# A change to a kernel

A Trainium2 kernel in raw Bass. Each change is traced through the code before it is run; then its result is given, and at the end why.

## The inputs

From the reference program:

~~~python
D_MODEL = 1024
BATCH = 1
SEQ = 2048
DEPTH = 2
DEC_BATCH = 8
DEC_SEQ = 4
PAST_LEN = 4096
PAGE_SIZE = 128
N_MIXERS = 2
N_A = (DEPTH + 1) // 2
N_B = DEPTH // 2
D_PLE = 256
EPS = 1e-6
D_RNN = D_MODEL
N_LRU_BLOCKS = 8
LRU_BLOCK = D_RNN // N_LRU_BLOCKS
CONV_W = 4
LRU_C = 8.0
HEAD_DIM = 64
N_HEADS = D_MODEL // HEAD_DIM
N_KV = N_HEADS // 4
GROUP = N_HEADS // N_KV
Q_W = N_HEADS * HEAD_DIM
KV_W = N_KV * HEAD_DIM
D_ATT = Q_W
WINDOW = 128
BLOCK = 128
ALIBI_MAX = 8.0
NEG_INF = -1e30
kernel_name = 'hybrid_rglru_swa_sink_decoder_step'
_drawn_inputs = setup_inputs
def setup_inputs(seed: int = 0) -> dict:
    key = jax.random.key(seed)
    ks = jax.random.split(key, 26)
    def nrm(k, shape, scale):
        return jax.random.normal(k, shape, jnp.float32) * scale
    a0 = jax.random.uniform(ks[20], (N_A, D_RNN), jnp.float32, 0.9, 0.999)
    s0 = a0 ** (1.0 / LRU_C)
    return {
        'x_prompt': nrm(ks[0], (BATCH, SEQ, D_MODEL), 1.0),
        'x_sample': nrm(ks[1], (DEC_BATCH, DEC_SEQ, D_MODEL), 1.0),
        'p_prompt': nrm(ks[2], (DEPTH, BATCH, SEQ, D_PLE), 1.0),
        'p_sample': nrm(ks[3], (DEPTH, DEC_BATCH, DEC_SEQ, D_PLE), 1.0),
        'state_lru_h': nrm(ks[4], (N_A, DEC_BATCH, D_RNN), 0.5),
        'state_conv': nrm(ks[5], (N_A, DEC_BATCH, CONV_W - 1, D_RNN), 1.0),
        'cache_k': nrm(ks[6], (N_B, DEC_BATCH, WINDOW, N_KV, HEAD_DIM), 1.0),
        'cache_v': nrm(ks[7], (N_B, DEC_BATCH, WINDOW, N_KV, HEAD_DIM), 1.0),
        'norm_g': 1.0 + nrm(ks[8], (DEPTH, D_MODEL), 0.02),
        'final_norm_g': 1.0 + nrm(ks[9], (D_MODEL,), 0.02),
        'ple_norm_g': 1.0 + nrm(ks[10], (DEPTH, D_MODEL), 0.02),
        'w_ple_gate': nrm(ks[11], (DEPTH, D_MODEL, D_MODEL), D_MODEL ** -0.5),
        'w_ple_proj': nrm(ks[12], (DEPTH, D_PLE, D_MODEL), D_PLE ** -0.5),
        'w_in_a': nrm(ks[13], (N_A, D_MODEL, 2 * D_RNN), D_MODEL ** -0.5),
        'conv_w_a': nrm(ks[14], (N_A, CONV_W, D_RNN), CONV_W ** -0.5),
        'conv_b_a': nrm(ks[15], (N_A, D_RNN), 0.01),
        'w_rgate': nrm(ks[16], (N_A, N_LRU_BLOCKS, LRU_BLOCK, LRU_BLOCK), LRU_BLOCK ** -0.5),
        'b_rgate': nrm(ks[17], (N_A, D_RNN), 0.01),
        'w_igate': nrm(ks[18], (N_A, N_LRU_BLOCKS, LRU_BLOCK, LRU_BLOCK), LRU_BLOCK ** -0.5),
        'b_igate': nrm(ks[19], (N_A, D_RNN), 0.01),
        'lru_lambda': jnp.log(s0) - jnp.log1p(-s0),
        'w_out_a': nrm(ks[21], (N_A, D_RNN, D_MODEL), D_RNN ** -0.5),
        'w_in_b': nrm(ks[22], (N_B, D_MODEL, Q_W + 2 * KV_W + D_ATT), D_MODEL ** -0.5),
        'sinks': nrm(ks[23], (N_B, N_HEADS), 0.5),
        'w_out_b': nrm(ks[24], (N_B, D_ATT, D_MODEL), D_ATT ** -0.5),
    }
def setup_inputs(seed=0):
    import zlib
    import numpy as np
    out = dict(_drawn_inputs(seed))
    spreads = {}
    factors = {'final_norm_g': 8.11, 'ple_norm_g': 29.313, 'b_rgate': 8.0, 'b_igate': 8.0, 'sinks': 7.054}
    for name, (base, spread) in spreads.items():
        noise = np.random.default_rng([zlib.crc32(name.encode()), seed]).standard_normal(out[name].shape)
        drawn = base * np.exp(spread * noise) if base else spread * noise
        out[name] = jnp.asarray(drawn.astype(out[name].dtype))
    for name, factor in factors.items():
        out[name] = (out[name] * factor).astype(out[name].dtype)
    return out
~~~

## The kernel

This version passes the check below. Parts that the changes do not touch are left out, as marked.

~~~python
from contextlib import ExitStack
import concourse.bass as bass
from concourse import mybir
F32 = mybir.dt.float32
F32R = mybir.dt.float32r
ALU = mybir.AluOpType
ACT = mybir.ActivationFunctionType
AX_X = mybir.AxisListType.X
D = 1024
KT = D // 128
SEQ = 2048
GROUPS = 4
TP = SEQ // GROUPS
NSEQ, ST = 8, 4
SG = NSEQ // GROUPS
TS = SG * ST
T = TP + TS
C = T // 2
TB = C - TS
TAPS = 4
PREV = TAPS - 1
SEG = PREV + ST
PAD = 2
FLAT = TP + PAD + SG * SEG
XBW = FLAT + PREV
S0 = TP + PAD
NH, HD, NKV = 16, 64, 4
WIN = 128
BLK = 128
NB = TP // BLK
NU = NB * NKV
SW = WIN + ST
EPS = 1e-6
MASKED = 1e33
ORDER = [("X", 0), ("X", 1), ("X", 2)]
# ... lines 36 to 47 left out
G1 = len(ORDER)
ORDER += [("g", m) for m in range(KT)]
O1 = len(ORDER)
ORDER += [("o", m) for m in range(KT)]
Z1 = len(ORDER)
for _m in range(KT):
# ... lines 54 to 61 stand in the diff
_turn = 0
for _b in ORDER:
# ... lines 64 to 75 left out
V_G0, V_G1, V_P0, V_P1, V_FIN = 0, 8, 16, 24, 32
V_CW, V_CB, V_BR, V_BI, V_LAM, V_SINK, V_SINKS = 40, 72, 80, 88, 96, 104, 120
# ... lines 78 to 84 stand in the diff
        self.per, self.head, self.step = per, head, step
    def at(self, g, n):
        if isinstance(g, tuple):
            g, n = g[0], n + g[1] * self.per
        assert (isinstance(g, int) and g) or self.head + n > 0
        return g * (self.per * self.step) + (self.head + n) * self.step
def build(nc, A):
    ctx = ExitStack()
    with ctx:
# ... lines 94 to 97 left out
        def sb(name, shape, dt=F32):
            n = 4
            for s in shape:
                n *= s
            off = place[0]
            place[0] += (n + 31) // 32 * 32
            return sb_at(name, shape, dt, off)
        H = sb("resid", [KT, T])
        a_at = place[0]
        Ahi = sb("a_hi", [KT, T], F32R)
        Alo = sb("a_lo", [KT, T], F32R)
        Bhi = sb("b_hi", [KT, T], F32R)
        Blo = sb("b_lo", [KT, T], F32R)
        Q = sb_at("q", [KT, T], F32, a_at)
        LR = sb("lru_or_o", [4, FLAT])
# ... lines 113 to 118 left out
        VN = sb_at("vs_new", [SG, NKV * HD], F32, p_at + 8 * 2 * SG * SW + 4 * SG * NKV * HD)
# ... lines 120 to 123 left out
        WRI = sb("w_ri", [2 * KT, 128])
# ... lines 125 to 134 left out
        SC = sb_at("scores", [3, 4, 2 * BLK], F32, t_at)
        PT = sb_at("probs_t", [2, 4 * BLK], F32, t_at + 12288)
        VT = sb_at("v_t", [2, T], F32, t_at)
        PS_ = sb_at("p_stage", [2, T], F32, t_at)
# ... lines 139 to 145 stand in the diff
        ACC = sb("square_sum", [T])
        ACCN = sb("square_sum_in0", [T])
        DIST = sb("dist", [2 * BLK])
# ... lines 149 to 151 left out
        ONE = sb("ones", [128])
        VEC = sb("vec", [NVEC])
# ... lines 154 to 156 left out
        OS = sb("os", [KT, TS])
# ... lines 158 to 169 left out
        PSUM = ctx.enter_context(nc.psum_tensor("psum", [128, 8, 512], F32))
# ... lines 171 to 174 left out
        def samples(ap):
            return ap.rearrange("p (s t) -> p s t", t=ST)
        def segments(ap):
            return ap.rearrange("p (s w) -> p s w", w=SEG)
        def stage(name, per, head=0, step=1):
            return Stage(nc, ctx, name, per, head, step)
# ... lines 181 to 184 left out
        w_in = [stage(f"w_in{i}", NBLK // STAGE, step=16) for i in range(STAGE)]
# ... lines 186 to 200 left out
        hi = {o: stage(o + "_hi", KT) for o in ops}
        lo = {o: stage(o + "_lo", KT) for o in ops}
        p_hi, p_lo = stage("p_hi_done", 2), stage("p_lo_done", 2)
        norms = ("in0", "fin", "pl0", "in1", "pl1")
        squared = {o: stage("sq_" + o, KT) for o in norms}
        added = {o: stage("add_" + o, KT - 1, head=int(o == "fin")) for o in norms}
        ms_done = stage("ms_done", NORMS)
        root_done = stage("root_done", NORMS)
        h_new = {o: stage("h_" + o, KT) for o in ("in1", "fin")}
        y_fin = stage("y_fin", KT)
        xc_done = stage("xc_done", KT)
        ri_done = stage("ri_done", KT)
# ... lines 213 to 216 left out
        lru_done = stage("lru_done", KT)
        tanh_done = stage("tanh_done", 4 * KT)
        y_val = {o: stage(o + "_val", KT) for o in ("y0", "y1")}
# ... lines 220 to 226 left out
        p_ready = stage("p_ready", NU + 1)
        t_done = stage("t_done", NU + 1)
# ... lines 229 to 234 stand in the diff
        act_chain = stage("act_chain", ACT_CHAIN)
        block = ctx.enter_context(nc.Block())
        @block.sync
        def _(sp):
            def load_weights(g, j):
                if not (isinstance(g, int) and j < STAGE):
                    sp.wait_ge(w_lo.sem, w_lo.at(g, j - STAGE + 1))
                c, s = j % NBLK, j % STAGE
                if is_small(c):
                    n = KT * (ORDER[c][0] == "p") + ORDER[c][1]
                    sp.dma_start(WS[:, s, 0:2, :], A["w_small"][n]).then_inc(w_in[s].sem, 16)
                else:
                    n = sum(not is_small(x) for x in range(c))
                    sp.dma_start(WS[:, s, :, :], A["w_big"][n]).then_inc(w_in[s].sem, 16)
# ... lines 249 to 257 left out
            def load_x(g, k, group):
                if k >= 2 or not isinstance(g, int):
                    sp.wait_ge(lo["in0"].sem, lo["in0"].at(g, k - 1))
                sp.dma_start(XS[:, k % 2, :], group_of(A["x"], group)[:, k, :]).then_inc(x_in[k % 2].sem, 16)
            load_x(0, 0, 0)
            load_x(0, 1, 0)
# ... lines 264 to 277 stand in the diff
                    if c == 11:
# ... lines 279 to 306 left out
                        sp.dma_start(vo[WIN - ST:], VN[0:ST]).then_inc(kv_out.sem, 16)
# ... lines 308 to 315 stand in the diff
            sp.dma_start(A["h_out"], HC[:]).then_inc(end_out.sem, 16)
            sp.dma_start(A["conv_out"], CC[:]).then_inc(end_out.sem, 16)
            sp.dma_start(A["k_out"], K[:, :, 0:BLK]).then_inc(end_out.sem, 16)
            sp.dma_start(A["v_out"], V[:, 0, :]).then_inc(end_out.sem, 16)
            sp.wait_ge(end_out.sem, 5 * 16)
# ... lines 321 to 328 stand in the diff
                n = 2 if is_small(j) else KT
                pool.wait_ge(w_hi.sem, w_hi.at(g, j + 1))
                nc.gpsimd.tensor_tensor(WL[:, j % RING, 0:n, :], WS[:, j % STAGE, 0:n, :],
                                        WH[:, j % RING, 0:n, :].bitcast(F32), ALU.subtract).then_inc(w_lo.sem, 1)
            def add_square(g, o, k):
                acc = ACCN if o == "in0" else ACC
                slot = {"fin": 0, "in0": 1}.get(o, k % 2)
                pool.wait_ge(squared[o].sem, squared[o].at(g, k + 1))
# ... lines 337 to 368 stand in the diff
            def link(g, ins):
                chain[0] += 1
                ins.then_inc(act_chain.sem, 1)
                act.wait_ge(act_chain.sem, act_chain.at(g, chain[0]))
            def split_high(g, j):
                act.wait_ge(w_in[j % STAGE].sem, w_in[j % STAGE].at(g, j // STAGE + 1))
                if not (isinstance(g, int) and j < RING):
                    act.wait_ge(proj_done.sem, proj_done.at(g, j - RING + 1))
                n = 2 if is_small(j) else KT
                nc.scalar.activation(WH[:, j % RING, 0:n, :], WS[:, j % STAGE, 0:n, :], ACT.Copy).then_inc(w_hi.sem, 1)
# ... lines 379 to 387 left out
            def x_tile(g, k):
                act.wait_ge(x_in[k % 2].sem, x_in[k % 2].at(g, k // 2 + 1))
                square(g, "in0", k, XS[:, k % 2, :])
                scaled_high(g, "in0", k, Ahi[:, k, :], XS[:, k % 2, :], V_G0 + k)
            def root(g, n, banks, dst):
# ... lines 393 to 401 stand in the diff
                    act.wait_ge(lru_done.sem, lru_done.at(g, n))
# ... lines 403 to 410 left out
                link(g, nc.scalar.activation(AA[:], TR[:], ACT.Exp, scale=C1[:, 0, n:n + 1], bias=C1[:, 0, n:n + 1]))
                nc.scalar.activation(TR[:], AA[:], ACT.Square).then_inc(decay_done.sem, 1)
# ... lines 413 to 421 stand in the diff
                for i in range(4):
                    nc.scalar.activation(sc[:, i, 0:width], sc[:, i, 0:width], ACT.Exp, bias=NM[:, s, i:i + 1],
                                         accum_out=DEN[:, s, i:i + 1])
                nc.scalar.activation(ES[:, s, :], ES[:, s, :], ACT.Exp).then_inc(exp_done.sem, 1)
            act.wait_ge(consts_in.sem, 6 * 16)
            act.wait_ge(dve_setup.sem, 2)
# ... lines 428 to 455 stand in the diff
                        square(g, o, m, H[:, m, :])
                        scaled_high(g, o, m, dst[:, m, :], H[:, m, :], V_P + m)
                        if m == 6:
# ... lines 459 to 462 left out
                            nc.scalar.activation(Phi[:], PS_[:], ACT.Copy).then_inc(p_hi.sem, 1)
# ... lines 464 to 472 stand in the diff
                        scaled_high(g, "in1", m, Bhi[:, m, :], H[:, m, :], V_G1 + m)
                    if kind == "p":
                        act.wait_ge(h_new["fin"].sem, h_new["fin"].at(g, m + 1))
                        square(g, "fin", m, H[:, m, :])
                    if c in (Q1 + 1, Q1 + 2):
# ... lines 478 to 481 left out
                        nc.scalar.activation(VN[0:ST, :, t * 128:(t + 1) * 128],
# ... lines 483 to 514 stand in the diff
                                 bias=EPT[:, 0:1]).then_inc(root_done.sem, 1)
        @block.vector
        def _(dve):
            v = nc.vector
            chain = [0]
            def link(g, ins):
                chain[0] += 1
                ins.then_inc(dve_chain.sem, 1)
                dve.wait_ge(dve_chain.sem, dve_chain.at(g, chain[0]))
            def product(g, c):
                dve.wait_ge(proj_done.sem, proj_done.at(g, c + 1))
            def low(g, o, k, dst_lo, dst_hi, src, col):
# ... lines 527 to 536 stand in the diff
            def conv(g, n, p):
                xb = XB[:, n % 2, :]
                product(g, AT["X", n])
                seg = segments(xb[:, S0 + PREV:])
                if n == 0:
                    dve.wait_ge(state_in.sem, state_in.at(g, 2))
                v.tensor_copy(seg[:, :, 0:PREV], CST[:, n])
                v.tensor_copy(xb[:, 0:PREV], CC[:, n])
                v.tensor_tensor(xb[:, PREV:PREV + C], PSUM[:, 2 * p, 0:C], RN[:, 0:C], ALU.mult)
                v.tensor_tensor(xb[:, PREV + C:PREV + TP], PSUM[:, 2 * p + 1, 0:TB], RN[:, C:TP], ALU.mult)
                v.tensor_tensor(seg[:, :, PREV:], samples(PSUM[:, 2 * p + 1, TB:C]), samples(RN[:, TP:T]),
                                ALU.mult).then_inc(proj_free.sem, 1)
                dve.wait_ge(proj_free.sem, proj_free.at(g, AT["X", n] + 1))
# ... lines 550 to 561 left out
            def recur(g, n):
                dve.wait_ge(decay_done.sem, decay_done.at(g, n + 1))
                v.scalar_tensor_tensor(TR[:], TR[:], 1.0, TH[:], ALU.add, ALU.mult).then_inc(q2_done.sem, 1)
                dve.wait_ge(xc_done.sem, xc_done.at(g, n + 1))
                v.scalar_tensor_tensor(TI[:], TI[:], 1.0, XC[:, n % 2, :], ALU.add, ALU.mult)
                link(g, v.memset(segments(AA[:, S0:])[:, :, PREV - 1], 0.0))
# ... lines 568 to 573 stand in the diff
            def half_gate(g, c, slot, r):
# ... lines 575 to 583 stand in the diff
                product(g, c + 1)
                v.scalar_tensor_tensor(halves(GH[:, s, :]), halves(TG[:, s, :]), 1.0, pair(3), ALU.add,
                                       ALU.mult).then_inc(proj_free.sem, 1)
# ... lines 587 to 610 left out
            def divide(g, ev, sc, width):
# ... lines 612 to 614 left out
                link(g, v.reciprocal(DEN[:, s, :], DEN[:, s, :]))
# ... lines 616 to 626 stand in the diff
                ins.then_inc(dve_setup.sem, 1)
# ... lines 628 to 650 left out
            for n in range(FREE_HEAD):
# ... lines 652 to 657 stand in the diff
                link(g, v.memset(XB[:, :, PREV + TP:PREV + S0], 0.0))
                for c in range(NBLK):
# ... lines 660 to 685 stand in the diff
                    if kind in "Oo":
# ... lines 687 to 694 left out
                        if m == KT - 1:
# ... lines 696 to 698 left out
                            v.tensor_tensor(Plo[:], PS_[:], Phi[:].bitcast(F32), ALU.subtract).then_inc(p_lo.sem, 1)
                    if kind in "Zz":
                        i = (KT if kind == "Z" else 3 * KT) + m
                        if m == 0:
                            inverse(g, N_PL0 if kind == "Z" else N_PL1, R[:])
# ... lines 704 to 716 stand in the diff
# ... lines 717 to 727 left out
                    if kind == "q":
# ... lines 729 to 731 left out
                        if m == KT - 1:
                            dve.wait_ge(proj_free.sem, proj_free.at(g, c + 1))
                            for s in range(SG):
                                ins = v.tensor_copy(
                                    QS[:, s, :, 0:2 * ST].rearrange("p k (j t) -> p k j t", t=ST),
# ... lines 737 to 743 stand in the diff
                                        ALU.add).then_inc(s_read.sem, 1)
                        dve.wait_ge(s_read.sem, s_read.at(g, 1))
# ... lines 746 to 766 stand in the diff
                        v.tensor_copy(DIST0[:], DIST[:]).then_inc(carry_done.sem, 1)
                assert chain[0] == DVE_CHAIN, chain[0]
            chain[0] = 0
            dve.wait_ge(root_done.sem, root_done.at(GROUPS, 1))
            link(GROUPS, v.reciprocal(R[:], R[:]))
            for k in range(KT):
                final(GROUPS, k)
        @block.tensor
        def _(pe):
            def project(g, c, hi_t, lo_t, ready, k0=0, k1=None):
# ... lines 777 to 782 left out
                for k in range(k0, k1):
                    if ready is not None:
                        pe.wait_ge(ready.sem, ready.at(g, k + 1))
                    for n, (w, x) in enumerate(((WH, hi_t), (WH, lo_t), (WL, hi_t))):
                        for a in range(2):
                            ins = nc.tensor.matmul(PSUM[:, 2 * p + a, 0:C], w[:, s, k, :], x[:, k, a * C:(a + 1) * C],
                                                   start=(k == 0 and n == 0), stop=(k == nk - 1 and n == 2))
                if k1 == nk:
                    ins.then_inc(proj_done.sem, 1)
            def mean_square(g, o, acc, roots):
                pe.wait_ge(added[o].sem, added[o].at(g, KT - 1))
                if roots:
                    pe.wait_ge(root_done.sem, root_done.at(g, roots))
                for a in range(2):
                    ins = nc.tensor.matmul(PSUM[:, 4 + a, 0:C], ONE[:], acc[:, a * C:(a + 1) * C], start=True, stop=True)
                ins.then_inc(ms_done.sem, 1)
            def final_sum(g):
                pe.wait_ge(added["fin"].sem, added["fin"].at(g, 0))
                pe.wait_ge(proj_free.sem, proj_free.at(g, 0))
                for a in range(2):
                    ins = nc.tensor.matmul(PSUM[:, 6 + a, 0:C], ONE[:], ACC[:, a * C:(a + 1) * C], start=True, stop=True)
                ins.then_inc(ms_done.sem, 1)
# ... lines 805 to 830 left out
            def unit_scores(g, u):
                kv, b = divmod(u, NB)
                pe.wait_ge(s_read.sem, s_read.at(g, u + 1))
                for j in range(2):
                    for par in range(2):
                        h0 = 64 * par
                        keys = K if key_half(kv, par) else KX
                        ins = nc.tensor.matmul(PSUM[:, 4 + par, j * 2 * BLK:(j + 1) * 2 * BLK],
                                               Q[h0:h0 + 64, 2 * kv + j, b * BLK:(b + 1) * BLK],
                                               keys[h0:h0 + 64, kv // 2, b * BLK:(b + 2) * BLK], start=True, stop=True)
                ins.then_inc(s_done.sem, 1)
# ... lines 842 to 862 left out
            def sample_scores(g):
                for kv in range(NKV):
                    for s in range(SG):
                        for par in range(2):
                            h0 = 64 * par
                            keys = KS if key_half(kv, par) else KSX
                            ins = nc.tensor.matmul(PSUM[32 * kv:32 * kv + 32, 4 + par, s * SW:(s + 1) * SW],
                                                   QS[h0:h0 + 64, s, kv, :], keys[h0:h0 + 64, kv // 2, s, :],
                                                   start=True, stop=True)
# ... lines 872 to 878 stand in the diff
                    ins = nc.tensor.matmul(PSUM[0:ST, 7, i * 128:(i + 1) * 128], ss[:, i * SW + WIN:(i + 1) * SW],
                                           IDN[:], start=True, stop=True)
                ins.then_inc(t_done.sem, 1)
            def sample_values(g):
# ... lines 883 to 885 left out
                for par in range(2):
                    for s in range(SG):
                        for kv in range(NKV):
# ... lines 889 to 892 left out
                            ins = nc.tensor.matmul(o, VN[0:ST, s, kv * HD:(kv + 1) * HD], PT[0:ST, 1, cols],
                                                   start=False, stop=True)
                ins.then_inc(o_done.sem, 1)
# ... lines 896 to 919 stand in the diff
                        project(g, c, Phi, Plo, None)
                    elif kind in "Zzkvq":
                        a, b, o = (Ahi, Alo, "pl0") if kind == "Z" else (Bhi, Blo, "pl1" if kind == "z" else "in1")
                        if c in (Z0, L1, Z1):
                            project(g, c, a, b, lo[o])
                            n = {Z0: N_PL0, L1: N_IN1, Z1: N_PL1}[c]
# ... lines 926 to 931 stand in the diff
                        turn_values(g, 1)
                    if c == G1 - 1:
                        project(g, G1, Bhi, Blo, None, 0, KT // 2)
                        pe.wait_ge(q_ready.sem, q_ready.at(g, 1))
# ... lines 936 to 955 stand in the diff
# ... lines 956 to 981 left out
    for kv in range(NKV):
# ... lines 983 to 1039 left out
~~~

## The check

Each version is built for the chip and then run in the instruction-level simulator with its race detector on. The run must end, and the outputs must be finite and agree with the reference within bounds. A version can fail by a data race, a semaphore race, a deadlock, NaN or inf, wrong values, a read of memory that it has not written, or a refusal by the build. The simulator fills memory that was never written with NaN and refuses most reads of bytes that still belong to an earlier tile.

## Change 1, to the kernel above

~~~diff
--- before.py
+++ after.py
@@ -54,8 +54,11 @@
     ORDER += [("z", _m), ("p", _m)]
 NBLK = len(ORDER)
 AT = {b: c for c, b in enumerate(ORDER)}
-RING, STAGE = 3, 2
+RING, STAGE = 4, 2
+AHEAD = RING - 1
 assert NBLK % RING == 0 and NBLK % STAGE == 0
+FILL = (KT - 2) * KT // NU
+WHOLE = {max(0, -(-KT * (j - 1) // FILL) - 1): j for j in range(1, KT)}
 RI_BEFORE = {2: 0, 3: 1}
 RI_BEFORE.update({2 * n: n for n in range(2, KT)})
 PAIR = []
@@ -78,7 +81,7 @@
 NVEC = 124
 N_IN0, N_FIN, N_PL0, N_IN1, N_PL1 = range(5)
 NORMS = 5
-DVE_CHAIN, ACT_CHAIN = 146, 8
+DVE_CHAIN, ACT_CHAIN = 130, 8
 class Stage:
     def __init__(self, nc, ctx, name, per, head=0, step=1):
         self.sem = ctx.enter_context(nc.semaphore(name))
@@ -139,7 +142,7 @@
         XS = sb_at("x_stage", [2, T], F32, t_at + 8 * T)
         assert 16384 <= place[0] - t_at and 16 * T <= place[0] - t_at
         GH = sb("gate_half", [2, T])
-        TG = sb("gate_tanh", [2, T])
+        TG = sb("gate_tanh", [3, T])
         R = sb("inv_rms", [T])
         RN = sb("inv_rms_in0", [T])
         SQ = sb("square", [2, T])
@@ -229,6 +232,7 @@
         pt_ready = stage("pt_ready", NU + 1)
         o_done = stage("o_done", NU + 1)
         o_read = stage("o_read", NU)
+        silu_done = stage("silu_done", 2 * KT)
         os_read = stage("os_read", 1)
         carry_done = stage("carry_done", 1)
         dve_chain = stage("dve_chain", DVE_CHAIN)
@@ -264,14 +268,16 @@
             for dst, src in ((VEC[:], A["vec"]), (DIST[:], A["dist"][0]), (DIST0[:], A["dist"][1]),
                              (TBS[:], A["bias_s"]), (IDN[:], A["ident"]), (WRI[:], A["w_ri"])):
                 sp.dma_start(dst, src).then_inc(consts_in.sem, 16)
-            load_weights(0, 0)
-            load_weights(0, 1)
+            for j in range(STAGE):
+                load_weights(0, j)
             sp.dma_start(H[:], A["x"][0]).then_inc(h_in.sem, 16)
             for k in range(2, KT):
                 load_x(0, k, 0)
+            for j in range(STAGE, AHEAD):
+                load_weights(0, j)
             with sp.Fori(0, GROUPS) as g:
                 for c in range(NBLK):
-                    load_weights(g, c + STAGE)
+                    load_weights(g, c + AHEAD)
                     if c == 0:
                         sp.dma_start(CST[:], group_of(A["conv_state"], g)).then_inc(state_in.sem, 16)
                         sp.dma_start(HST[:], group_of(A["h_state"], g)).then_inc(state_in.sem, 16)
@@ -308,8 +314,11 @@
                     if c == O1 + 4:
                         sp.wait_ge(proj_done.sem, proj_done.at(g, O1 + 1))
                         sp.dma_start(PS_[:], group_of(A["p1"], g)).then_inc(p_in.sem, 16)
-                    if c > Z1 and (c - Z1) % 2:
-                        load_x((g, 1), (c - Z1) // 2, g + 1)
+                    if c == O1 + 5:
+                        load_x((g, 1), 0, g + 1)
+                        load_x((g, 1), 1, g + 1)
+                    if c > Z1 and (c - Z1) % 2 and (c - Z1) // 2 + 2 < KT:
+                        load_x((g, 1), (c - Z1) // 2 + 2, g + 1)
             sp.wait_ge(y_fin.sem, y_fin.at(GROUPS, KT))
             sp.dma_start(A["y_out"][GROUPS], H[:]).then_inc(end_out.sem, 16)
             sp.wait_ge(carry_done.sem, carry_done.at(GROUPS, 0))
@@ -321,8 +330,8 @@
             sp.wait_ge(y_out.sem, y_out.at(GROUPS, 0))
             sp.wait_ge(state_out.sem, state_out.at(GROUPS, 0))
             sp.wait_ge(kv_out.sem, kv_out.at(GROUPS, 0))
-            for s in range(STAGE):
-                sp.wait_ge(w_in[s].sem, w_in[s].at(GROUPS, 1))
+            for j in range(AHEAD):
+                sp.wait_ge(w_in[j % STAGE].sem, w_in[j % STAGE].at(GROUPS, j // STAGE + 1))
         @block.gpsimd
         def _(pool):
             def split_low(g, j):
@@ -337,32 +346,66 @@
                 if k >= 2:
                     pool.wait_ge(added[o].sem, added[o].at(g, k - 1))
                 nc.gpsimd.tensor_tensor(acc[:], acc[:], SQ[:, slot, :], ALU.add).then_inc(added[o].sem, 1)
+            def y_value(g, o, i, t):
+                pool.wait_ge(silu_done.sem, silu_done.at(g, i + 1))
+                tg = TG[:, t % 3]
+                if o == "y0":
+                    nc.gpsimd.tensor_tensor(tg[:, 0:TP], tg[:, 0:TP], LR[:, t % 4, 0:TP], ALU.mult)
+                    ins = nc.gpsimd.tensor_tensor(samples(tg[:, TP:T]), samples(tg[:, TP:T]),
+                                                  segments(LR[:, t % 4, S0:])[:, :, PREV:], ALU.mult)
+                else:
+                    pool.wait_ge(o_read.sem, o_read.at(g, 4 * (t // 2) + NB))
+                    nc.gpsimd.tensor_tensor(tg[:, 0:TP], tg[:, 0:TP], LR[:, t % 4, 0:TP], ALU.mult)
+                    ins = nc.gpsimd.tensor_tensor(tg[:, TP:T], tg[:, TP:T], OS[:, t, :], ALU.mult)
+                ins.then_inc(y_val[o].sem, 1)
+            def y_low(g, o, t, dst_lo, dst_hi):
+                pool.wait_ge(hi[o].sem, hi[o].at(g, t + 1))
+                nc.gpsimd.tensor_tensor(dst_lo[:, t, :], TG[:, t % 3, :], dst_hi[:, t, :].bitcast(F32),
+                                        ALU.subtract).then_inc(lo[o].sem, 1)
             nc.gpsimd.memset(ONE[:], 1.0).then_inc(memset_done.sem, 1)
             for t in (HC, CC, K, KX, V, QS):
                 nc.gpsimd.memset(t[:], 0.0).then_inc(memset_done.sem, 1)
             nc.gpsimd.memset(ACC[:], 0.0).then_inc(added["fin"].sem, 1)
             nc.gpsimd.memset(EPT[:], EPS).then_inc(memset_done.sem, 1)
-            split_low(0, 0)
-            split_low(0, 1)
+            for j in range(AHEAD):
+                split_low(0, j)
             for k in range(1, KT):
                 add_square(0, "in0", k)
             with pool.Fori(0, GROUPS) as g:
                 for c in range(NBLK):
                     kind, m = ORDER[c - 1] if c else ("", 0)
-                    sum_first = m and kind in "Oo" or m == KT - 1
+                    if kind == "G":
+                        y_value(g, "y0", m, m)
+                        split_low(g, c + AHEAD)
+                        y_low(g, "y0", m, Blo, Bhi)
+                        continue
+                    if kind == "g":
+                        split_low(g, c + AHEAD)
+                        if m in (1, 3, 4, 6):
+                            kv = (1, 3, 4, 6).index(m)
+                            for t in (2 * kv, 2 * kv + 1):
+                                y_value(g, "y1", KT + t, t)
+                            for t in (2 * kv, 2 * kv + 1):
+                                y_low(g, "y1", t, Alo, Ahi)
+                        continue
+                    sum_first = m and kind in "Oo"
                     if not sum_first:
-                        split_low(g, c + 2)
+                        split_low(g, c + AHEAD)
                     if m and kind in "Oo":
                         add_square(g, "pl0" if kind == "O" else "pl1", m)
-                    if m and kind == "P":
+                    if kind == "P" and m > 1:
+                        add_square(g, "in1", m - 1)
+                    if kind == "P" and m == KT - 1:
                         add_square(g, "in1", m)
-                    if m and kind == "p":
-                        add_square(g, "fin", m)
-                        add_square((g, 1), "in0", m)
+                    if kind == "p":
+                        if m > 1:
+                            add_square(g, "fin", m - 1)
+                        if m < KT - 1:
+                            add_square((g, 1), "in0", m + 1)
                     if sum_first:
-                        split_low(g, c + 2)
+                        split_low(g, c + AHEAD)
+                add_square(g, "fin", KT - 2)
                 add_square(g, "fin", KT - 1)
-                add_square((g, 1), "in0", KT - 1)
         @block.scalar
         def _(act):
             chain = [0]
@@ -393,9 +436,12 @@
                 act.wait_ge(ms_done.sem, ms_done.at(g, n + 1))
                 nc.scalar.activation(halves(dst), PSUM[:, banks:banks + 2, 0:C], ACT.Sqrt, scale=1.0 / D,
                                      bias=EPT[:, 0:1]).then_inc(root_done.sem, 1)
-            def gate_tanh(g, c, slot):
+            def gate_tanh(g, c, o=None):
+                t = ORDER[c][1]
                 act.wait_ge(proj_free.sem, proj_free.at(g, c + 1))
-                nc.scalar.activation(TG[:, slot, :], GH[:, slot, :], ACT.Tanh).then_inc(tanh_done.sem, 1)
+                if o and t >= 3:
+                    act.wait_ge(lo[o].sem, lo[o].at(g, t - 2))
+                nc.scalar.activation(TG[:, t % 3 if o else t % 2, :], GH[:, t % 2, :], ACT.Tanh).then_inc(tanh_done.sem, 1)
             def gates(g, n):
                 act.wait_ge(ri_done.sem, ri_done.at(g, n + 1))
                 if n:
@@ -413,9 +459,9 @@
             def decay_root(g, n):
                 act.wait_ge(q2_done.sem, q2_done.at(g, n + 1))
                 nc.scalar.activation(TR[:], TR[:], ACT.Sqrt, scale=0.25).then_inc(q2_root.sem, 1)
-            def y_high(g, o, t, dst, slot):
+            def y_high(g, o, t, dst):
                 act.wait_ge(y_val[o].sem, y_val[o].at(g, t + 1))
-                nc.scalar.activation(dst[:, t, :], TG[:, slot, :], ACT.Copy).then_inc(hi[o].sem, 1)
+                nc.scalar.activation(dst[:, t, :], TG[:, t % 3, :], ACT.Copy).then_inc(hi[o].sem, 1)
             def exps(g, ev, sc, width):
                 s = ev if ev == 0 else 1 + (ev - 1) % 3
                 act.wait_ge(nm_ready.sem, nm_ready.at(g, ev + 1))
@@ -428,28 +474,29 @@
             nc.scalar.activation(SP[:, 1, :], SP[:, 0, :], ACT.Exp, scale=-1.0).then_inc(act_setup.sem, 1)
             act.wait_ge(dve_setup.sem, 3)
             act.wait_ge(memset_done.sem, 8)
-            split_high(0, 0)
-            split_high(0, 1)
+            for j in range(STAGE):
+                split_high(0, j)
             for k in range(KT):
                 x_tile(0, k)
+            for j in range(STAGE, AHEAD):
+                split_high(0, j)
+            root(0, N_IN0, 4, RN[:])
             with act.Fori(0, GROUPS) as g:
                 chain[0] = 0
                 for c in range(NBLK):
                     kind, m = ORDER[c]
                     if kind == "g":
                         continue
-                    split_high(g, c + 2)
+                    split_high(g, c + AHEAD)
+                    if c and ORDER[c - 1][0] == "G":
+                        y_high(g, "y0", ORDER[c - 1][1], Bhi)
                     if c == 1:
-                        root(g, N_IN0, 4, RN[:])
                         root(g, N_FIN, 6, R[:])
                     if c in RI_BEFORE:
                         gates(g, RI_BEFORE[c])
-                    if kind == "G":
-                        gate_tanh(g, c, m % 2)
-                    if c in RI_BEFORE:
                         decay_root(g, RI_BEFORE[c])
                     if kind == "G":
-                        y_high(g, "y0", m, Bhi, m % 2)
+                        gate_tanh(g, c, "y0")
                     if kind in "Oo":
                         o, V_P, dst = ("pl0", V_P0, Ahi) if kind == "O" else ("pl1", V_P1, Bhi)
                         act.wait_ge(proj_free.sem, proj_free.at(g, c + 1))
@@ -464,9 +511,14 @@
                     if c in (Z0, L1, Z1):
                         root(g, {Z0: N_PL0, L1: N_IN1, Z1: N_PL1}[c], 4, R[:])
                     if kind in "Zz":
-                        gate_tanh(g, c, m % 2)
+                        gate_tanh(g, c)
                         if kind == "z":
-                            x_tile((g, 1), m)
+                            if m == 0:
+                                x_tile((g, 1), 0)
+                            if m < KT - 1:
+                                x_tile((g, 1), m + 1)
+                            else:
+                                root((g, 1), N_IN0, 4, RN[:])
                     if kind == "P":
                         act.wait_ge(h_new["in1"].sem, h_new["in1"].at(g, m + 1))
                         square(g, "in1", m, H[:, m, :])
@@ -483,32 +535,34 @@
                                              PSUM[0:ST, 4 + t, 0:SG * 128].rearrange("p (s f) -> p s f", f=128),
                                              ACT.Copy).then_inc(v_ready.sem, 1)
                     if c == G1 - 1:
-                        split_high(g, G1 + 2)
-                        exps(g, 0, SC[:, 1].rearrange("p a b -> p (a b)")[:, 0:4 * SW].rearrange(
+                        split_high(g, G1 + AHEAD)
+                        exps(g, 0, SC[:, 2].rearrange("p a b -> p (a b)")[:, 0:4 * SW].rearrange(
                             "p (i w) -> p i w", w=SW), SW)
-                        gate_tanh(g, G1, 0)
+                        gate_tanh(g, G1, "y1")
+                        exps(g, 1, SC[:, 0], 2 * BLK)
                         act.wait_ge(t_done.sem, t_done.at(g, 1))
                         nc.scalar.activation(PT[:, 0, :], PSUM[:, 6, :], ACT.Copy)
                         nc.scalar.activation(PT[0:ST, 1, :], PSUM[0:ST, 7, :], ACT.Copy).then_inc(pt_ready.sem, 1)
-                        exps(g, 1, SC[:, 0], 2 * BLK)
                         for u in range(NU):
                             kv, b = divmod(u, NB)
                             if u + 1 < NU:
                                 exps(g, u + 2, SC[:, (u + 1) % 3], 2 * BLK)
                             act.wait_ge(t_done.sem, t_done.at(g, u + 2))
                             nc.scalar.activation(PT[:], PSUM[:, 6:8, :], ACT.Copy).then_inc(pt_ready.sem, 1)
-                            if u % 2 == 0 and u // 2 + 1 < KT:
-                                split_high(g, G1 + u // 2 + 3)
+                            if u in WHOLE:
+                                split_high(g, G1 + WHOLE[u] + AHEAD)
                             act.wait_ge(o_done.sem, o_done.at(g, u + 2))
                             s = 2 * (kv % 2)
                             nc.scalar.activation(LR[:, s:s + 2, b * BLK:(b + 1) * BLK],
                                                  PSUM[:, 6, 0:2 * BLK].rearrange("p (j q) -> p j q", j=2),
                                                  ACT.Copy).then_inc(o_read.sem, 1)
-                            if b == NB - 1:
-                                for t in (2 * kv, 2 * kv + 1):
-                                    y_high(g, "y1", t, Ahi, t % 2)
-                            if u % 2 and u // 2 + 1 < KT:
-                                gate_tanh(g, G1 + u // 2 + 1, (u // 2 + 1) % 2)
+                            if b == 0 and u:
+                                for t in (2 * kv - 2, 2 * kv - 1):
+                                    y_high(g, "y1", t, Ahi)
+                            if u in WHOLE:
+                                gate_tanh(g, G1 + WHOLE[u], "y1")
+                        y_high(g, "y1", KT - 2, Ahi)
+                        y_high(g, "y1", KT - 1, Ahi)
                 assert chain[0] == ACT_CHAIN, chain[0]
             act.wait_ge(ms_done.sem, ms_done.at(GROUPS, 1))
             nc.scalar.activation(halves(R[:]), PSUM[:, 6:8, 0:C], ACT.Sqrt, scale=1.0 / D,
@@ -527,10 +581,6 @@
                 dve.wait_ge(hi[o].sem, hi[o].at(g, k + 1))
                 v.scalar_tensor_tensor(dst_lo[:, k, :], src, VEC[:, col:col + 1], dst_hi[:, k, :].bitcast(F32),
                                        ALU.mult, ALU.subtract).then_inc(lo[o].sem, 1)
-            def y_low(g, o, k, dst_lo, dst_hi, slot):
-                dve.wait_ge(hi[o].sem, hi[o].at(g, k + 1))
-                v.tensor_tensor(dst_lo[:, k, :], TG[:, slot, :], dst_hi[:, k, :].bitcast(F32),
-                                ALU.subtract).then_inc(lo[o].sem, 1)
             def inverse(g, n, dst):
                 dve.wait_ge(root_done.sem, root_done.at(g, n + 1))
                 link(g, v.reciprocal(dst, dst))
@@ -568,6 +618,8 @@
                 dve.wait_ge(q2_root.sem, q2_root.at(g, n + 1))
                 link(g, v.tensor_tensor(TI[:], TI[:], TR[:], ALU.mult))
                 link(g, v.tensor_copy(segments(TI[:, S0:])[:, :, PREV - 1], HST[:, n]))
+                if n >= 4:
+                    dve.wait_ge(y_val["y0"].sem, y_val["y0"].at(g, n - 3))
                 link(g, v.tensor_tensor_scan(LR[:, n % 4, :], AA[:], TI[:], HC[:, n:n + 1], ALU.mult, ALU.add))
                 v.tensor_copy(HSO[:, n], segments(LR[:, n % 4, S0:])[:, :, SEG - 1])
                 v.tensor_copy(HC[:, n:n + 1], LR[:, n % 4, TP - 1:TP]).then_inc(lru_done.sem, 1)
@@ -575,9 +627,11 @@
                 product(g, c)
                 v.scalar_tensor_tensor(halves(GH[:, slot, :]), pair(PAIR[c]), 0.5, halves(r), ALU.mult,
                                        ALU.mult).then_inc(proj_free.sem, 1)
-            def silu(g, i, slot):
-                dve.wait_ge(tanh_done.sem, tanh_done.at(g, i + 1))
-                link(g, v.scalar_tensor_tensor(TG[:, slot, :], TG[:, slot, :], 1.0, GH[:, slot, :], ALU.add, ALU.mult))
+            def silu(g, i):
+                dve.wait_ge(tanh_done.sem, tanh_done.at(g, (i if i < KT else i + KT) + 1))
+                tg = TG[:, i % KT % 3, :]
+                v.scalar_tensor_tensor(tg, tg, 1.0, GH[:, i % 2, :], ALU.add, ALU.mult)\
+                 .then_inc(silu_done.sem, 1)
             def embed(g, c, i, m, o):
                 s = m % 2
                 dve.wait_ge(tanh_done.sem, tanh_done.at(g, i + 1))
@@ -616,11 +670,6 @@
                 for i in range(4):
                     ins = v.tensor_scalar(sc[:, i, 0:width], sc[:, i, 0:width], DEN[:, s, i:i + 1], None, ALU.mult)
                 ins.then_inc(p_ready.sem, 1)
-            def gated(g, t):
-                s = t % 2
-                silu(g, 2 * KT + t, s)
-                v.tensor_tensor(TG[:, s, 0:TP], TG[:, s, 0:TP], LR[:, t % 4, 0:TP], ALU.mult)
-                v.tensor_tensor(TG[:, s, TP:T], TG[:, s, TP:T], OS[:, t, :], ALU.mult).then_inc(y_val["y1"].sem, 1)
             n_set = [0]
             def setup(ins):
                 n_set[0] += 1
@@ -652,6 +701,7 @@
                 v.memset(SP[:, n, :], 0.0).then_inc(proj_free.sem, 1)
             for k in range(KT):
                 low(0, "in0", k, Alo, Ahi, XS[:, k % 2, :], V_G0 + k)
+            inverse(0, N_IN0, RN[:])
             with dve.Fori(0, GROUPS) as g:
                 chain[0] = 0
                 dve.wait_ge(lo["in0"].sem, lo["in0"].at(g, KT))
@@ -660,26 +710,16 @@
                     kind, m = ORDER[c]
                     if kind == "g":
                         continue
+                    if c in RI_BEFORE:
+                        recur(g, RI_BEFORE[c])
+                    if kind == "X":
+                        conv(g, m, PAIR[c])
                     if c == 2:
-                        recur(g, 0)
-                    if c == 1:
-                        inverse(g, N_IN0, RN[:])
-                        conv(g, 0, PAIR[0])
-                        conv(g, 1, PAIR[1])
                         inverse(g, N_FIN, R[:])
-                    if kind == "X" and c > 1:
-                        conv(g, m, PAIR[c])
                     if kind == "G":
                         half_gate(g, c, m % 2, RN[:])
-                    if c in RI_BEFORE and c > 2:
-                        recur(g, RI_BEFORE[c])
-                    if kind == "G":
-                        silu(g, m, m % 2)
-                        v.tensor_tensor(TG[:, m % 2, 0:TP], TG[:, m % 2, 0:TP], LR[:, m % 4, 0:TP], ALU.mult)
-                        v.tensor_tensor(samples(TG[:, m % 2, TP:T]), samples(TG[:, m % 2, TP:T]),
-                                        segments(LR[:, m % 4, S0:])[:, :, PREV:], ALU.mult)\
-                         .then_inc(y_val["y0"].sem, 1)
-                        y_low(g, "y0", m, Blo, Bhi, m % 2)
+                        dve.wait_ge(lru_done.sem, lru_done.at(g, m + 1))
+                        silu(g, m)
                     if 3 <= c < 7:
                         final(g, 2 * (c - 3))
                         final(g, 2 * (c - 3) + 1)
@@ -704,13 +744,15 @@
                         half_gate(g, c, m % 2, R[:])
                         if kind == "Z" and m:
                             low(g, "in1", m - 1, Blo, Bhi, H[:, m - 1, :], V_G1 + m - 1)
-                        if kind == "z" and m:
-                            low((g, 1), "in0", m - 1, Alo, Ahi, XS[:, (m - 1) % 2, :], V_G0 + m - 1)
+                        if kind == "z":
+                            for k in ((0, 1) if m == 0 else (m + 1,)):
+                                if k < KT:
+                                    low((g, 1), "in0", k, Alo, Ahi, XS[:, k % 2, :], V_G0 + k)
                         embed(g, c, i, m, "in1" if kind == "Z" else "fin")
                         if m == KT - 1 and kind == "Z":
                             low(g, "in1", m, Blo, Bhi, H[:, m, :], V_G1 + m)
                         if m == KT - 1 and kind == "z":
-                            low((g, 1), "in0", m, Alo, Ahi, XS[:, m % 2, :], V_G0 + m)
+                            inverse((g, 1), N_IN0, RN[:])
                     if kind == "k":
                         if m == 0:
                             inverse(g, N_IN1, R[:])
@@ -737,7 +779,7 @@
                                     Q[:, :, TP + s * ST:TP + (s + 1) * ST].rearrange("p (k j) t -> p k j t", j=2))
                             ins.then_inc(q_ready.sem, 1)
                     if c == G1 - 1:
-                        ss = SC[:, 1].rearrange("p a b -> p (a b)")[:, 0:4 * SW]
+                        ss = SC[:, 2].rearrange("p a b -> p (a b)")[:, 0:4 * SW]
                         s4 = ss.rearrange("p (i w) -> p i w", w=SW)
                         dve.wait_ge(s_done.sem, s_done.at(g, 1))
                         v.tensor_tensor(ss.rearrange("p (a w) -> p a w", a=2), PSUM[:, 4:6, 0:SG * SW], TBS[:],
@@ -746,21 +788,23 @@
                         row_max(g, 0, s4, V_SINKS)
                         half_gate(g, G1, 0, R[:])
                         divide(g, 0, s4, SW)
-                        dve.wait_ge(o_done.sem, o_done.at(g, 1))
-                        v.tensor_copy(OS[:].rearrange("p a b -> p (a b)"), PSUM[:, 6, 0:KT * TS]).then_inc(os_read.sem, 1)
                         scores(g, 0)
+                        silu(g, KT)
                         for u in range(NU):
                             kv, b = divmod(u, NB)
                             if u + 1 < NU:
                                 scores(g, u + 1)
+                            if u == 0:
+                                dve.wait_ge(o_done.sem, o_done.at(g, 1))
+                                v.tensor_copy(OS[:].rearrange("p a b -> p (a b)"),
+                                              PSUM[:, 6, 0:KT * TS]).then_inc(os_read.sem, 1)
                             divide(g, u + 1, SC[:, u % 3], 2 * BLK)
-                            if b == NB - 1:
-                                dve.wait_ge(o_read.sem, o_read.at(g, u + 1))
-                                for t in (2 * kv, 2 * kv + 1):
-                                    gated(g, t)
-                                    y_low(g, "y1", t, Alo, Ahi, t % 2)
-                            if u % 2 and u // 2 + 1 < KT:
-                                half_gate(g, G1 + u // 2 + 1, (u // 2 + 1) % 2, R[:])
+                            if u in WHOLE:
+                                j = WHOLE[u]
+                                half_gate(g, G1 + j, j % 2, R[:])
+                            elif u - 1 in WHOLE:
+                                silu(g, KT + WHOLE[u - 1])
+                        silu(g, 2 * KT - 1)
                         for t in (K, KX):
                             v.tensor_copy(t[:, :, 0:BLK], t[:, :, TP:TP + BLK])
                         v.tensor_copy(V[:, 0, :], V[:, NB, :])
@@ -872,7 +916,7 @@
                 ins.then_inc(s_done.sem, 1)
             def sample_turn(g):
                 pe.wait_ge(p_ready.sem, p_ready.at(g, 1))
-                ss = SC[:, 1].rearrange("p a b -> p (a b)")
+                ss = SC[:, 2].rearrange("p a b -> p (a b)")
                 for i in range(4):
                     nc.tensor.transpose(PSUM[:, 6, i * 128:(i + 1) * 128], ss[:, i * SW:i * SW + WIN], IDN[:])
                 for i in range(4):
@@ -896,24 +940,30 @@
             pe.wait_ge(consts_in.sem, 6 * 16)
             pe.wait_ge(memset_done.sem, 8)
             nc.tensor.matmul(PSUM[:, 0, 0:128], ONE[:], ONE[:], start=True, stop=True).then_inc(proj_done.sem, 1)
+            mean_square(0, "in0", ACCN, 0)
             with pe.Fori(0, GROUPS) as g:
                 for c in range(NBLK):
                     kind, m = ORDER[c]
-                    if c == 1:
-                        mean_square(g, "in0", ACCN, 0)
-                        final_sum(g)
                     if c in RI_BEFORE:
                         gate_products(g, RI_BEFORE[c])
                     if c == G1 - 1:
                         pe.wait_ge(k_swapped.sem, k_swapped.at(g, 4))
                         pe.wait_ge(ks_in.sem, ks_in.at(g, 3))
                         pe.wait_ge(v_ready.sem, v_ready.at(g, 2))
-                    if kind in "XG":
+                    if c == 1:
+                        project(g, c, Ahi, Alo, None, 0, KT // 2)
+                        final_sum(g)
+                        project(g, c, Ahi, Alo, None, KT // 2)
+                    elif kind in "XG":
                         project(g, c, Ahi, Alo, lo["in0"] if c == 0 else None)
-                    elif kind == "O":
-                        project(g, c, Bhi, Blo, lo["y0"] if m == 0 else None)
-                    elif kind == "o":
-                        project(g, c, Ahi, Alo, lo["y1"] if m == 0 else None)
+                    elif kind in "Oo":
+                        a, b, o = (Bhi, Blo, "y0") if kind == "O" else (Ahi, Alo, "y1")
+                        if m == 0:
+                            for k0, k1 in ((0, KT - 2), (KT - 2, KT)):
+                                project(g, c, a, b, lo[o], k0, k1)
+                                project(g, c + 1, a, b, None, k0, k1)
+                        if m > 1:
+                            project(g, c, a, b, None)
                     elif kind in "Pp":
                         if m == 0:
                             pe.wait_ge(p_lo.sem, p_lo.at(g, 1 + (kind == "p")))
@@ -926,6 +976,8 @@
                             mean_square(g, o, ACC, n)
                         else:
                             project(g, c, a, b, None)
+                        if c == Z1 + 2 * (KT - 1):
+                            mean_square((g, 1), "in0", ACCN, 0)
                     if c == Q1:
                         turn_values(g, 0)
                     if c == Q1 + 1:
@@ -936,20 +988,21 @@
                         project(g, G1, Bhi, Blo, None, KT // 2)
                         sample_scores(g)
                         project(g, G1 + 1, Bhi, Blo, None, 0, KT // 2)
+                        unit_scores(g, 0)
+                        project(g, G1 + 1, Bhi, Blo, None, KT // 2)
                         sample_turn(g)
+                        unit_scores(g, 1)
                         sample_values(g)
-                        unit_scores(g, 0)
-                        unit_scores(g, 1)
                         for u in range(NU):
                             if u + 2 < NU:
                                 unit_scores(g, u + 2)
                             unit_turn(g, u)
-                            j = G1 + 1 + (u + 1) // 2
-                            if j < O1:
-                                if u % 2 == 0:
-                                    project(g, j, Bhi, Blo, None, KT // 2)
-                                else:
-                                    project(g, j, Bhi, Blo, None, 0, KT // 2)
+                            k = 2 * KT + FILL * u
+                            end = k + FILL
+                            while k < end:
+                                stop = min(end, (k // KT + 1) * KT)
+                                project(g, G1 + k // KT, Bhi, Blo, None, k % KT, stop - k // KT * KT)
+                                k = stop
                             unit_values(g, u)
             final_sum(GROUPS)
 def kernel(**inputs):
~~~

### Trace

1. The hunks in diff order.
- Constants: `RING` goes from 3 to 4, with new `AHEAD` (3), `FILL` and `WHOLE`; `DVE_CHAIN` goes from 146 to 130.
- Memory: `TG` has three slots, and `WH`/`WL` follow `RING`. New semaphore `silu_done`.
- SP: the weight prologue loads blocks 0 and 1, then x tiles, then block 2. In-loop loads run at `c + AHEAD`, x loads come earlier, and the end waits change.
- Pool: `split_low` runs for j = 0, 1, 2 before the `in0` squares. `y_value`/`y_low` move here, and the square order changes.
- ACT: the prologue splits 0 and 1, then runs eight `x_tile`, then split 2, then `root`. Tanh slots are `t % 3`. The attention order and `WHOLE` pacing are new.
- DVE: `y_low` and `gated` are removed, `silu` signals `silu_done`, `inverse` for `N_IN0` moves to the prologue and to the last `z`, and sample scores move to `SC[:, 2]`.
- PE: `mean_square` for `in0` moves to the prologue and the last `z`; projections are split into k ranges.

2. Block count and wrap. The blocks are 8 each of X, G, O, Z, P, q, g, o, z, p plus two k and two v by the 256-wide KV, giving 84. 84 % 4 = 0 and 84 % 2 = 0, so the assertion holds. `FILL` = 6*8/16 = 3. `WHOLE` for j = 1..7 has keys 0, 5, 7, 10, 13, 15 for j = 2..7; j = 1 gives max(0, -1) = 0, which collides with j = 2: ceil(8/3) - 1 = 2. Corrected: j = 2 gives key 2, j = 3 gives ceil(16/3) - 1 = 5, j = 4 gives 7, j = 5 gives 10, j = 6 gives 13, j = 7 gives 13 (ceil(40/3) = 14) for j = 6 and ceil(48/3) - 1 = 15 for j = 7. The keys 0, 2, 5, 7, 10, 13, 15 are distinct.

3. The weight ring in steady state. `load_weights(g, c + 3)` waits for `w_lo` at j - 1, so the low split of j - 2 has read that WS slot. `split_high` for j waits `proj_done.at(g, j - 3)`, so block j - 4, the previous owner of the WH and WL slots, has been projected. `split_low` follows `w_hi` and inherits that. This part is ordered.

4. Prologue on SP. Blocks 0 and 1 load freely, H follows, and tiles 2 to 7 wait on `lo["in0"]`, which DVE makes. Then `load_weights(0, 2)` waits `w_lo.at(0, 1)`. Block 2 is therefore issued only after the eight x tiles have been admitted. The last x load needs `lo["in0"]` at 6.

5. Prologue on ACT, in queue order: `split_high(0, 0)`, `split_high(0, 1)`, `x_tile(0, 0)` to `x_tile(0, 7)`, then `split_high(0, 2)`. So `w_hi` reaches 3 only after every `x_tile`. On SP, block 2 also comes after `load_x(0, 7, 0)`, which needs low parts of tile 5, which need ACT's `x_tile` 5.

6. Prologue on Pool, in queue order: `for j in range(AHEAD): split_low(0, j)`, and only then `for k in range(1, KT): add_square(0, "in0", k)`. `split_low(0, 2)` opens with `pool.wait_ge(w_hi.sem, w_hi.at(g, j + 1))`, that is `w_hi` at 3. Pool's first `add_square` therefore lies behind ACT's eighth `x_tile`.

7. Can ACT finish eight `x_tile` without Pool? `x_tile` calls `square(g, "in0", k, ...)`. `add_square` shows where squares land: `slot = {"fin": 0, "in0": 1}.get(o, k % 2)`, so every `in0` tile from k = 1 uses the single slot `SQ[:, 1, :]`, while tile 0 must go straight to `ACCN`, since the adds begin at k = 1. Tile 1 fills `SQ[:, 1]` and tile 2 must overwrite it. Pool reads it in `add_square(0, "in0", 1)`.

The body of `square` is in left-out lines, so its wait text cannot be quoted. Two cases remain. If `square` waits for `added["in0"]`, ACT stops at tile 2 for `added` at 1, Pool stops for `w_hi` at 3, and neither moves. If it does not wait, tile 2 overwrites a square Pool has not added.

8. Which case is it? In the version before, ACT ran ahead through the same eight tiles with Pool adding behind it. The other visible waits on ACT's path are `x_in`, reached through SP's wait on `lo["in0"]`, and that comes from DVE's `low`, which needs only `hi["in0"]`. None of these passes through Pool's adds. A version without a race must therefore hold the overwrite by `added` inside `square`. The old order worked because Pool needed only `w_hi` at 2 before its adds, and ACT issued splits 0 and 1 first.

9. The cycle, with values: ACT at `x_tile(0, 2)` needs `added["in0"]` = 1; Pool at `split_low(0, 2)` needs `w_hi` = 3, while `w_hi` = 2. SP stalls at a later x load, DVE at `low` for tile 2, and PE at `mean_square(0, "in0", ACCN, 0)`, which needs seven adds. No engine can break this on any schedule.

10. DVE links. The new prologue call `inverse(0, N_IN0, RN[:])` goes through `link`, so `dve_chain` enters the loop at 1, yet `dve_chain = stage("dve_chain", DVE_CHAIN)` has no head. Link 1 of group 0 waits for 1, already met, so every link is one short. In `recur`, `tensor_tensor_scan` reads `TI` after `tensor_copy` with a wait that only the earlier product meets. The Trainium skill, on the Vector engine, states that the drain does not make such a read safe without a semaphore. That would be a race in the loop body.

11. The last `z` of each group calls `inverse((g, 1), N_IN0, RN[:])`. `link` waits `dve_chain.at((g, 1), k)`, which is (g + 1)*130 + k, while the semaphore stands at g*130 + k + 1. DVE alone increments it, so DVE would wait on itself for ever. The link count itself agrees: sixteen `silu` links went, 146 - 16 = 130.

12. Remaining places, briefly. Y values on Pool use SBUF `TG`, `LR` and `OS` only, so no PSUM operand reaches Pool. The SBUF total cannot be formed from the printed lines.

13. Ranking. The prologue cycle of steps 5 to 9 comes before any loop trip; the race of step 10 lies in the loop and is never reached; the self-wait of step 11 is a second deadlock later. Step 8 rests on inference about an unprinted wait, but without that wait the previous version would race. The forecast is a hang.

Verdict before the run: it deadlocks (chance of passing: 2 in 100).

### Result

The version deadlocked.

~~~text
DeadlockException: Deadlock detected!
simulate(): machine quiescent with 24 timeline(s) still parked — deadlock:
  core 0 I-127: parked on SemWait { wait: SyncWait { sync_type: semaphore, id: 127, ant_name: Some("in0_lo"), wait_mode: sem_ge_imm, wait_value: Some(3), wait_reg: None }, receive_overhead_ns: 0 }
  core 0 I-1308: parked on SemWait { wait: SyncWait { sync_type: semaphore, id: 140, ant_name: Some("add_in0"), wait_mode: sem_ge_imm, wait_value: Some(1), wait_reg: None }, receive_overhead_ns: 8 }
  core 0 I-2554: parked on SemWait { wait: SyncWait { sync_type: semaphore, id: 121, ant_name: Some("in0_hi"), wait_mode: sem_ge_imm, wait_value: Some(3), wait_reg: None }, receive_overhead_ns: 7 }
[cut]
~~~

## Trying a fix

Steps 5 to 9 found it: I-1308 is ACT at `x_tile(0, 2)`, wanting `add_in0` at 1; I-127 (`in0_lo`, 3) and I-2554 (`in0_hi`, 3) follow. Pool's `split_low(0, 2)` must follow the squares. Steps 10 and 11 name the `dve_chain` slips, mended too.

~~~diff
--- before.py
+++ after.py
@@ -236,5 +236,5 @@
         os_read = stage("os_read", 1)
         carry_done = stage("carry_done", 1)
-        dve_chain = stage("dve_chain", DVE_CHAIN)
+        dve_chain = stage("dve_chain", DVE_CHAIN, head=1)
         act_chain = stage("act_chain", ACT_CHAIN)
         block = ctx.enter_context(nc.Block())
@@ -368,8 +368,10 @@
             nc.gpsimd.memset(ACC[:], 0.0).then_inc(added["fin"].sem, 1)
             nc.gpsimd.memset(EPT[:], EPS).then_inc(memset_done.sem, 1)
-            for j in range(AHEAD):
+            for j in range(STAGE):
                 split_low(0, j)
             for k in range(1, KT):
                 add_square(0, "in0", k)
+            for j in range(STAGE, AHEAD):
+                split_low(0, j)
             with pool.Fori(0, GROUPS) as g:
                 for c in range(NBLK):
@@ -399,11 +401,10 @@
                         add_square(g, "in1", m)
                     if kind == "p":
-                        if m > 1:
-                            add_square(g, "fin", m - 1)
+                        if m:
+                            add_square(g, "fin", m)
                         if m < KT - 1:
                             add_square((g, 1), "in0", m + 1)
                     if sum_first:
                         split_low(g, c + AHEAD)
-                add_square(g, "fin", KT - 2)
                 add_square(g, "fin", KT - 1)
         @block.scalar
@@ -565,5 +566,5 @@
                         y_high(g, "y1", KT - 1, Ahi)
                 assert chain[0] == ACT_CHAIN, chain[0]
-            act.wait_ge(ms_done.sem, ms_done.at(GROUPS, 1))
+            act.wait_ge(ms_done.sem, ms_done.at(GROUPS, 2))
             nc.scalar.activation(halves(R[:]), PSUM[:, 6:8, 0:C], ACT.Sqrt, scale=1.0 / D,
                                  bias=EPT[:, 0:1]).then_inc(root_done.sem, 1)
@@ -584,5 +585,5 @@
             def inverse(g, n, dst):
                 dve.wait_ge(root_done.sem, root_done.at(g, n + 1))
-                link(g, v.reciprocal(dst, dst))
+                link(g[0] if isinstance(g, tuple) else g, v.reciprocal(dst, dst))
             def conv(g, n, p):
                 xb = XB[:, n % 2, :]
@@ -702,4 +703,5 @@
             for k in range(KT):
                 low(0, "in0", k, Alo, Ahi, XS[:, k % 2, :], V_G0 + k)
+            chain[0] = -1
             inverse(0, N_IN0, RN[:])
             with dve.Fori(0, GROUPS) as g:
@@ -812,5 +814,5 @@
                 assert chain[0] == DVE_CHAIN, chain[0]
             chain[0] = 0
-            dve.wait_ge(root_done.sem, root_done.at(GROUPS, 1))
+            dve.wait_ge(root_done.sem, root_done.at(GROUPS, 2))
             link(GROUPS, v.reciprocal(R[:], R[:]))
             for k in range(KT):
~~~

Pool now matches ACT's prologue order. DVE links total 1 + 4*130 + 1 = 522, the last wait. The last group's early `in0` norm makes `ms_done` 21, so the final waits need 22. Single-slot `fin` squares are added before ACT's next one, avoiding a likely cycle with `split_low`; seven adds remain. Left-out waits in `square`, `gate_products` and `scores`, written for the old order, are the main risk. Chance of passing: 66 in 100.

The patched version passed the check.

The run confirms that the version with all hunks ends with correct values in the simulator; it was not run on a chip. The patch cures the cycle. No run tested the hunks for `dve_chain`, the last waits or `fin` alone. The `fin` hunk guesses at a wait in the left-out body of `square` and gives up the change's one-step delay of those adds. The count in the last waits could equally be written `N_FIN + 1`.

## Why change 1 failed

The rule comes from the code and the message: on in-order queues, a wait that only work behind it can lead to being met never ends. Before the change ACT also split blocks 0 and 1 and then ran its eight tiles, but Pool split only blocks 0 and 1 before adding, so `w_hi` at 2 sufficed. A chip would hang too: the Trainium skill's page on debugging hangs lists an unsatisfiable set of semaphore waits among the causes of a hang.

The trace in hindsight. The forecast of a hang was right, for the right cause. Steps 5 to 9 decided it. Step 8 inferred the wait in the unprinted `square`; the message's `add_in0` confirms it. Step 7's claim that tile 0 goes to `ACCN` rests on the same unprinted body.

Step 2 is false in "keys 0, 5, 7, 10, 13, 15 for j = 2..7", in the collision and in "j = 7 gives 13"; the set it ends on, 0, 2, 5, 7, 10, 13, 15 for j = 1..7, recounts. Step 1's "Tanh slots are `t % 3`" is too wide: that holds for the G and g blocks, while `t % 3 if o else t % 2` keeps two slots for Z and z.

Steps 10 and 11 hold on the printed code, though no run showed either: one extra link, and a wait 129 too high. The patched version gives `dve_chain` a head of 1 and lets the last `z` count in its own group.

Step 12 missed another place: after the loop `ms_done` can already stand at 21, so `ms_done.at(GROUPS, 1)` does not wait for `final_sum`. The patched version waits at `(GROUPS, 2)`, likewise for `root_done`.

The trace also did not name the order of the `fin` adds. In the change Pool added square m only after `split_low` of a block that ACT splits after the `p` block m + 1. If `square` waits for that add before it refills the single `fin` slot, as it does for `in0`, this is another cycle. That wait is in left-out lines, and no run showed it for `fin`.

To carry over. When a prefetch depth grows in a prologue, list each engine's queue in order and check that the extra item does not wait on work another engine issues only after it needs this engine's later items. When a counted step moves out of a loop, recount each semaphore it increments, including the waits after the loop.
